# A change to a kernel

A Trainium2 kernel in raw Bass for eight cores. Each change is traced through the code before it is run; then its result is given, and at the end why.

## The inputs

From the reference program:

~~~python
D_MODEL = 1024
BATCH = 16
SEQ = 2048
DEPTH = 2
CHUNK = 64
N_MIXERS = 2
N_A = (DEPTH + 1) // 2
N_B = DEPTH // 2
CONV_W = 3
CONV_GROUPS = 16
HG_EXPAND = 128
HG_HEADS = D_MODEL // HG_EXPAND
HG_DV = D_MODEL // HG_HEADS
MEM_LEN = 256
X_HEADS = 4
X_HEAD_DIM = D_MODEL // X_HEADS
D_FF = ((8 * D_MODEL // 3 + 255) // 256) * 256
EPS = 1e-6
kernel_name = "hybrid_shortconv_hgrn2_memxattn"
def setup_inputs(seed: int = 0) -> dict:
    key = jax.random.key(seed)
    ks = jax.random.split(key, 24)
    d = D_MODEL
    def w(k, shape, fan_in):
        return jax.random.normal(k, shape, jnp.float32) * fan_in ** -0.5
    def gain(k, shape):
        return 1.0 + 0.02 * jax.random.normal(k, shape, jnp.float32)
    return {
        "x": jax.random.normal(ks[0], (BATCH, SEQ, d), jnp.float32),
        "mem": jax.random.normal(ks[1], (BATCH, MEM_LEN, d), jnp.float32),
        "norm_mix": gain(ks[2], (DEPTH, d)),
        "conv_w_in": w(ks[3], (N_A, d, 3 * d), d),
        "conv_w": w(ks[4], (N_A, CONV_W, d), CONV_W),
        "conv_w_out": w(ks[5], (N_A, d, d), d),
        "hgrn_w_in": w(ks[6], (N_B, d, 4 * d), d),
        "hgrn_w_out": w(ks[7], (N_B, d, d), d),
        "hgrn_norm": gain(ks[8], (N_B, d)),
        "hgrn_lb": 0.5 * jax.random.normal(ks[9], (DEPTH, d), jnp.float32),
        "norm_xattn": gain(ks[10], (DEPTH, d)),
        "norm_mem": gain(ks[11], (DEPTH, d)),
        "xattn_w_q": w(ks[12], (DEPTH, d, d), d),
        "xattn_w_kv": w(ks[13], (DEPTH, d, 2 * d), d),
        "xattn_w_o": w(ks[14], (DEPTH, d, d), d),
        "norm_ffn": gain(ks[15], (DEPTH, d)),
        "ffn_w_in": w(ks[16], (DEPTH, d, 2 * D_FF), d),
        "ffn_w_out": w(ks[17], (DEPTH, D_FF, d), D_FF),
        "final_norm": gain(ks[18], (d,)),
    }
~~~

## The kernel

This version passes the check below. Parts that the changes do not touch are left out, as marked.

~~~python
import numpy as np
from contextlib import ExitStack
import concourse.bass as bass
import concourse.mybir as mybir
from concourse.bass_utils import run_bass_kernel_spmd
F32 = mybir.dt.float32
BF16 = mybir.dt.bfloat16
U16 = mybir.dt.uint16
ALU = mybir.AluOpType
AF = mybir.ActivationFunctionType
AX = mybir.AxisListType
D = 1024
DFF = 2816
MEM = 256
EPS = 1e-6
NSLOT = 4
FFN_GROUPS = ((0, 8), (8, 8), (16, 6))
NU = 16
class Ledger:
    def __init__(self, nc, es, table):
        self.nc = nc
        self.es = es
        self.table = table
        self.count = {}
        self.at = {}
        self.bank = {}
        self.ends = {}
        self.sems = {}
    def sem(self, name):
        if name not in self.sems:
            self.sems[name] = self.es.enter_context(self.nc.semaphore("s_" + name))
        return self.sems[name]
    def inc(self, name, key, by=1):
        self.count[name] = self.count.get(name, 0) + by
        self.at[(name, key)] = self.count[name]
        return self.sem(name), by
    def value(self, name, key):
        return 1 if self.table is None else self.table.at[(name, key)]
    def bank_of(self, key):
        return 0 if self.table is None else self.table.bank[key]
    def end_of(self, k):
        return ("none", 0) if self.table is None else self.table.ends[k]
class Engine:
    def __init__(self, e, led):
        self.e = e
        self.led = led
        self.seen = {}
    def wait_ge(self, name, key):
        v = self.led.value(name, key)
        if v > self.seen.get(name, 0):
            self.seen[name] = v
            self.e.wait_ge(self.led.sem(name), v)
def ffn_pairs(gi):
    f0, nf = FFN_GROUPS[gi]
    return [f0 // 2 + q for q in range(nf // 2)]
# ... lines 56 to 78 left out
WEIGHTS = {n: i for i, n in enumerate(weight_blocks())}
def pack_weights(inputs):
    wp = np.zeros((len(WEIGHTS), 128, 8, 512), np.float32)
    for name, blocks in weight_blocks().items():
        j = WEIGHTS[name]
        for (wn, li, turned, r0, nkc, c0, ncol, dc) in blocks:
            w = inputs[wn][li].T if turned else inputs[wn][li]
            wp[j, :, :nkc, dc:dc + ncol] = w[r0:r0 + nkc * 128, c0:c0 + ncol].reshape(nkc, 128, ncol).transpose(1, 0, 2)
    return wp.reshape(len(WEIGHTS), 128, 8 * 512)
CST_NAMES = ["g_mix0", "g_xa0", "g_mem0", "g_ffn0", "g_mix1", "g_xa1", "g_mem1", "g_ffn1",
             "g_fin", "gn", "cw0", "cw1", "cw2", "lb0", "lb1"]
CST_OFF = {n: 8 * i for i, n in enumerate(CST_NAMES)}
NCST = 8 * len(CST_NAMES)
def _fm(v):
    return np.asarray(v, np.float32).reshape(8, 128).T
def pack_consts(inputs):
    parts = {"g_fin": inputs["final_norm"], "gn": inputs["hgrn_norm"][0],
             "lb0": inputs["hgrn_lb"][0], "lb1": inputs["hgrn_lb"][1]}
    for l in range(2):
        parts["g_mix%d" % l] = inputs["norm_mix"][l]
        parts["g_xa%d" % l] = inputs["norm_xattn"][l]
        parts["g_mem%d" % l] = inputs["norm_mem"][l]
        parts["g_ffn%d" % l] = inputs["norm_ffn"][l]
    for jj in range(3):
        parts["cw%d" % jj] = inputs["conv_w"][0][jj]
    return np.ascontiguousarray(np.concatenate([_fm(parts[n]) for n in CST_NAMES], axis=1))
def const_tables():
    s = np.arange(128)
    tri = (s[:, None] <= s[None, :]).astype(np.float32)
    return np.ascontiguousarray(np.concatenate([np.eye(128, dtype=np.float32), tri], axis=1))
def make_steps(NSEQ, NT):
    steps = []
    def add(kind, s, l, info, *uses):
        steps.append((kind, s, l, info, [(s, u) for u in uses]))
    def conv(s, m, tt):
        add("conv", s, 0, (m, tt), ("cin", m))
    def squares(s, l, name, tt, c0=0, c1=8):
        add("nsq", s, l, (name, tt, c0, c1))
    def sums(s, l, name, tt):
        add("nsum", s, l, (name, tt))
    def kv(l, k, d):
        add("kv", 0, l, (k, d), ("w" + k, l, d // 4))
    def hat(l, k, cb):
        add("hat", 0, l, (k, cb), ("wqT" if k == "k" else "wo", l, cb // 4))
    def out(s, l, name, p, nkc, tt):
        w = {"conv": ("cout", p), "xa": ("vhat", s, l, p)}.get(name) or ("fo", l, int(name[3:]), p)
        add("out", s, l, (name, p, nkc, tt), w)
    def closing_out(s, l, name, nkc, hook, first=None, ahead=False):
        for tt in range(NT):
            out(s, l, name, 0, nkc, tt)
            if tt == 0 and first is not None:
                add(first, s, l, None)
            if tt:
                sums(s, l, hook, tt - 1)
            early = ahead and tt in (1, 2)
            if early:
                squares(s + 1, 0, "mix0", tt - 1)
            else:
                squares(s, l, hook, tt, 0, 4)
            out(s, l, name, 1, nkc, tt)
            if early:
                sums(s + 1, 0, "mix0", tt - 1)
            squares(s, l, hook, tt, 0 if early else 4, 8)
    for s in range(NSEQ):
        if s == 0:
            squares(s, 0, "mix0", 0)
            sums(s, 0, "mix0", 0)
            conv(s, 0, 0)
            conv(s, 1, 0)
            squares(s, 0, "mix0", 1)
            sums(s, 0, "mix0", 1)
            conv(s, 0, 1)
            squares(s, 0, "mix0", 2)
            conv(s, 1, 1)
            sums(s, 0, "mix0", 2)
            conv(s, 2, 0)
            conv(s, 0, 2)
            conv(s, 1, 2)
# ... lines 157 to 232 left out
def emit(table, S, NSEQ):
    NT = S // 512
# ... lines 235 to 247 left out
    def piece_no(i, x=0):
        return place[steps[i][4][x]]
    nc = bass.Bass("TRN2", target_bir_lowering=False)
    xd = nc.dram_tensor("xT", [NSEQ, D, S], F32, kind="ExternalInput").ap()
    md = nc.dram_tensor("memT", [NSEQ, D, MEM], F32, kind="ExternalInput").ap()
    wpd = nc.dram_tensor("wp", [len(WEIGHTS), 128, 8 * 512], F32, kind="ExternalInput").ap()
    cstd = nc.dram_tensor("cst", [128, NCST], F32, kind="ExternalInput").ap()
    ctabd = nc.dram_tensor("ctab", [128, 256], F32, kind="ExternalInput").ap()
    od = nc.dram_tensor("outT", [NSEQ, D, S], F32, kind="ExternalOutput").ap()
    memd = nc.dram_tensor("memn1", [128, 8 * 512], BF16, kind="Internal").ap()
    hatd = nc.dram_tensor("hat", [2, 2, NSEQ, 2, 128, 8, 512], BF16, kind="Internal").ap()
    es = ExitStack()
    sb = lambda name, shape, dt: es.enter_context(nc.sbuf_tensor(name, shape, dt))
# ... lines 261 to 264 left out
    W = sb("work", [128, 46 * 256 + 16], F32)
    cst = sb("cst_sb", [128, NCST], F32)
    identb = sb("identb", [128, 128], BF16)
    onesb = sb("onesb", [128, 128], BF16)
# ... lines 269 to 276 left out
    PS = es.enter_context(nc.psum_tensor("ps", [128, 8 * 512], F32))
    led = Ledger(nc, es, table)
    inc = led.inc
    bank_of = led.bank_of
    def bank(b, n=1):
        return PS[:, b * 512:(b + n) * 512]
    def wf(k0, n):
        return W[:, int(k0 * 256):int(k0 * 256) + n]
    def wb(k0, n):
        return W[:, int(k0 * 256):int(k0 * 256) + n // 2].bitcast(BF16)
    def cc(name, c):
        o = CST_OFF[name] + c
        return cst[:, o:o + 1]
    def tsl(tt):
        return slice(tt * 512, (tt + 1) * 512)
    def nrm_early(key):
        return key[1] == "xa1" and key[2] < NT - 1
    def nrm_f_at(key):
        return (8 if nrm_early(key) else 36.0625) + 2 * (key[2] % 2)
    def nrm_q_at(key, c):
        if nrm_early(key):
            return 12 + c % 4
        return 40.0625 + c if c < 6 else (22 if key[1] in ("ffn0", "ffn1") else 34.0625) + c - 6
    def nrm_f(key):
        return wf(nrm_f_at(key), 512)
    def nrm_q(key, c):
        return wb(nrm_q_at(key, c), 512)
    MEMN_AT = (24, 0)
    STAGES = (2, 4)
    def memn(l, c, m0=0, n=512):
        if l == 1 and c >= 8:
            return aT[:, 6 + (c - 8) // 4, ((c - 8) % 4) * 512:((c - 8) % 4) * 512 + 512]
        return wb(MEMN_AT[l], 4096)[:, c * 512 + m0:c * 512 + m0 + n]
    def memraw(c):
        return wf(8, 4096)[:, c * 512:(c + 1) * 512]
    def kvT(d, m0, n):
        return wb(8, 4096)[:, d * 512 + m0:d * 512 + m0 + n]
    def stage(l, n):
        return wb(16 + 4 * (n % STAGES[l]), 2048)
    def hat_to(l, kv, n, h):
        if kv == "k":
            return stage(l, n).rearrange("p (s h m) -> p s h m", s=2, h=4)[:, :, h, :]
        return stage(l, n)[:, h * 512:(h + 1) * 512]
    def hat_from(l, kv, cb, h):
        ps = bank(bank_of(("hat", l, kv, cb, h)))
        return ps.rearrange("p (s m) -> p s m", s=2) if kv == "k" else ps
    def hat_no(kv, cb):
        return cb if kv == "k" else 8 + cb
    def xstage(tt, c):
        return wf(16 * tt, 4096)[:, c * 512:(c + 1) * 512]
    vcar = [wf(4, 514), wf(32, 514)]
    silu_buf = [wf(32, 512), wf(34, 512)]
    expP = [wb(24 + i, 512) for i in range(8)]
    hT_T = wf(0, 1024)
    h_qs = wf(4, 1024)
    h_L = wf(8, 1024)
    h_E = wf(12, 1024)
    h_v = [wb(16, 1024), wb(18, 1024)]
    h_q2 = [wb(20, 1024), wb(22, 1024)]
    h_k2 = wb(24, 1024)
    h_kT = wb(26, 1024)
    h_Am = wb(28, 1024)
    h_U = wf(30, 1024)
    h_Sd = wb(34, 1024)
    h_o2 = wb(36, 1024)
    h_y = wf(38, 1024)
    h_ri = wf(42, 1024)
    def blk(ap, i):
        return ap[:, i * 128:(i + 1) * 128]
    def half(ap, h):
        return ap[:, h * 512:(h + 1) * 512]
    def norm_src(key, c):
        s, name, tt = key
        if name == "mem":
            return memraw(c)
        if name == "mix0" and s > 0 and tt < 2:
            return xstage(tt, c)
        return xT[:, c, tsl(tt)]
    gname = {"mix0": "g_mix0", "mix1": "g_mix1", "xa0": "g_xa0", "xa1": "g_xa1", "ffn0": "g_ffn0",
             "ffn1": "g_ffn1", "fin": "g_fin"}
    def tensor_program(e):
        pe = Engine(e, led)
        ring = {"banks": list(range(8)), "n": 0, "freed": {}}
        def take(key, freed, b=None):
            if b is None:
                b = ring["banks"][ring["n"] % len(ring["banks"])]
                ring["n"] += 1
            if b in ring["freed"]:
                pe.wait_ge(*ring["freed"][b])
            ring["freed"][b] = freed
            led.bank[key] = b
            return bank(b)
        def piece(k):
            pe.wait_ge("slot%d" % (k % NSLOT), k)
            return slots[k % NSLOT]
        def norm_sums(key, b=None):
            ps = take(("nrm", key), ("nrm_ln", key), b)
            for c in range(8):
                pe.wait_ge("nrm_sq", (key, c))
                e.matmul(ps, lhsT=onesb[:], rhs=nrm_q(key, c), start=(c == 0),
                         stop=(c == 7)).then_inc(*inc("nrm_mm", (key, c)))
        def h_ready(s, ph, tt, kc):
            pe.wait_ge("nrm_h", ((s, ph, tt), kc))
        def conv(i, s, m, tt):
            slot = piece(piece_no(i))
            for sec in (2, 1, 0):
                freed = [("cv_a", (s, m, tt)), ("cv_v", (s, m, tt)), ("cv_u", (s, m, tt))][sec]
                ps = take(("conv", s, m, tt, sec), freed)
                for kc in range(8):
                    h_ready(s, "mix0", tt, kc)
                    mm = e.matmul(ps, lhsT=slot[:, kc, sec * 128:(sec + 1) * 128], rhs=hT[:, kc, tsl(tt)],
                                  start=(kc == 0), stop=(kc == 7))
                mm.then_inc(*inc("pe_conv", (s, m, tt, sec)))
            return "pe_conv", (s, m, tt, 0)
        def keys_values(i, l, kv, d):
            slot = piece(piece_no(i))
            j = d % 4
            if l == 0:
                pe.wait_ge("nrm_h", ((0, "mem", 0, 0), 7))
            else:
                pe.wait_ge("mld", 0)
            ps = take(("pkv", l, kv, d), ("pkv%d" % (d % 2), (l, kv, d)))
            for kc in range(8):
                mm = e.matmul(ps, lhsT=slot[:, kc, j * 128:(j + 1) * 128], rhs=memn(l, kc), start=(kc == 0), stop=(kc == 7))
            mm.then_inc(*inc("pe_pkv", (l, kv, d)))
            return "pe_pkv", (l, kv, d)
        def fold(i, l, kv, cb):
            slot = piece(piece_no(i))
            c = cb % 4
            for h in range(4):
                ps = take(("hat", l, kv, cb, h), ("hat%d" % (h % 2), (l, kv, cb, h)))
                for dk in range(2):
                    pe.wait_ge("pkv%d" % dk, (l, kv, 2 * h + dk))
                    if kv == "k":
                        mm = e.matmul(ps, lhsT=slot[:, 2 * h + dk, c * 128:(c + 1) * 128], rhs=kvT(2 * h + dk, 0, 512),
                                      start=(dk == 0), stop=(dk == 1))
                    else:
                        mm = e.matmul(ps, lhsT=kvT(2 * h + dk, c * 128, 128), rhs=slot[:, 2 * h + dk, :],
                                      start=(dk == 0), stop=(dk == 1))
                mm.then_inc(*inc("pe_hat", (l, kv, cb, h)))
            return "pe_hat", (l, kv, cb, 3)
        def out_tile(slot, s, l, name, p, nkc, tt):
            for mo in range(4):
                key = (s, l, name, p, tt, mo)
                ps = take(("out",) + key, ("o_x", key))
                for kc in range(nkc):
                    mm = e.matmul(ps, lhsT=slot[:, kc, mo * 128:(mo + 1) * 128], rhs=aT[:, kc, tsl(tt)],
                                  start=(kc == 0), stop=(kc == nkc - 1))
                mm.then_inc(*inc("pe_out", key))
        def out(i, s, l, info):
            name, p, nkc, tt = info
            slot = piece(piece_no(i))
            if name == "conv":
                pe.wait_ge("cv_a", (s, 7, tt))
            elif name == "xa":
                pe.wait_ge("sx_t", (s, l, 16 + 4 * tt + 3))
            else:
                pe.wait_ge("ff_a", (s, l, int(name[3:]), nkc - 1, tt))
            out_tile(slot, s, l, name, p, nkc, tt)
            return "pe_out", (s, l, name, p, tt, 3)
        def ffn_in(i, s, l, info):
            gi, lc0, tt = info
            slot = piece(piece_no(i))
            for l2 in range(2):
                key = (s, l, gi, lc0 + l2, tt)
                for ab in range(2):
                    ps = take(("ffn", key, ab), ("ff_s" if ab == 0 else "ff_a", key))
                    co = ab * 256 + l2 * 128
                    for kc in range(8):
                        h_ready(s, "ffn%d" % l, tt, kc)
                        mm = e.matmul(ps, lhsT=slot[:, kc, co:co + 128], rhs=hT[:, kc, tsl(tt)],
                                      start=(kc == 0), stop=(kc == 7))
                    mm.then_inc(*inc("pe_ffn", (key, ab)))
            return "pe_ffn", (key, 1)
        def turn(s, l, i):
            key = (s, l, i)
            ps = take(("tp", key), ("sx_t", key)).bitcast(BF16)
            pe.wait_ge("sx_n", key)
            for q in range(4):
                mm = e.transpose(blk(ps, q), blk(expP[i % 8], q), identb[:])
            mm.then_inc(*inc("pe_tp", key))
        def scores(st, s, l):
            for i in range(32):
# ... lines 460 to 463 left out
                for kc in range(8):
                    h_ready(s, "xa%d" % l, (i % 16) // 4, kc)
                    mm = e.matmul(ps, lhsT=hT[:, kc, i0:i0 + 128], rhs=slot[:, kc, :], start=(kc == 0), stop=(kc == 7))
                mm.then_inc(*inc("pe_sc", key))
                if i == 1:
                    norm_sums((s, "xa%d" % l, NT - 1))
# ... lines 470 to 473 left out
        def turns(s, l):
            for i in range(27, 32):
                turn(s, l, i)
        def hgrn(k0, s):
            def project(j, sec, h):
# ... lines 479 to 494 left out
                if h == 1:
                    mm.then_inc(*inc(name, (s, j)))
                    if tt == 3 and sec in (1, 3):
                        led.ends[k0 + 2 * g + sec // 2] = (name, (s, j))
            def turn_k(n):
                ps = take(("kT", s, n), ("d_kT", (s, n)), 4).bitcast(BF16)
                pe.wait_ge("d_k", (s, n))
                for b in range(4):
                    for h in range(2):
                        mm = e.transpose(blk(ps, 2 * b + h), blk(h_k2, 4 * h + b), identb[:])
                mm.then_inc(*inc("h_kT", (s, n)))
            def attend(n, h):
                ps = take(("A", s, n, h), ("d_m", (s, n, h)), 5 + h)
                pe.wait_ge("d_q", (s, n))
                for b in range(4):
                    c0 = (4 * h + b) * 128
                    mm = e.matmul(ps[:, b * 128 + 64:b * 128 + 128], lhsT=h_k2[:, c0:c0 + 128],
                                  rhs=h_q2[n % 2][:, c0 + 64:c0 + 128], start=(b == 0), stop=(b == 3))
                    if b == 0:
                        for x in range(4):
                            c1 = (4 * h + x) * 128
                            e.matmul(ps[0:64, x * 128:x * 128 + 64], lhsT=h_k2[:, c1:c1 + 64],
                                     rhs=h_q2[n % 2][:, c1:c1 + 64], start=False, stop=False)
                mm.then_inc(*inc("h_A", (s, n, h)))
            def outer(n, h):
                ps = take(("P", s, n, h), ("d_U", (s, n, h, 3)), 7 - h)
                pe.wait_ge("d_kT", (s, n))
                pe.wait_ge("a_v", (s, n))
                for b in range(4):
                    mm = e.matmul(blk(ps, b), lhsT=blk(h_kT, 2 * b + h), rhs=blk(h_v[n % 2], 2 * b + h),
                                  start=(b == 0), stop=(b == 3))
                mm.then_inc(*inc("h_P", (s, n, h)))
            def square_sums(n):
                pe.wait_ge("a_sq", (s, n))
                for h in range(2):
                    ps = take(("ss", s, n, h), ("a_rl", (s, n)), 4 + h)
                    mm = e.matmul(ps, lhsT=onesb[:], rhs=half(h_o2, h), start=True, stop=True)
                mm.then_inc(*inc("h_ss", (s, n)))
            def close(n):
                tt = n % 4
                for h in range(2):
                    ps = take(("O", s, n, h), ("d_y", (s, n)), 6 + h)
                    pe.wait_ge("d_m", (s, n, h))
                    for b in range(4):
                        mm = e.matmul(blk(ps, b), lhsT=blk(h_v[n % 2], 2 * b + h), rhs=blk(h_Am, 4 * h + b),
                                      start=(b == 0), stop=False)
                    for b in range(4):
                        if tt == 0 and b == 0:
                            continue
                        pe.wait_ge("p_Sd", (s, n, h, b))
                        mm = e.matmul(blk(ps, b), lhsT=blk(h_Sd, 4 * h + b), rhs=blk(h_q2[n % 2], 4 * h + b),
                                      start=False, stop=(b == 3))
                mm.then_inc(*inc("h_O", (s, n)))
            for j in range(NU):
                project(j, 0, 0)
# ... lines 550 to 572 left out
            n = NU - 1
            pe.wait_ge("d_f", (s, 12))
            out_tile(sl[0], s, 1, "hgrn", 0, 8, 0)
            turn_k(n)
# ... lines 577 to 581 left out
            square_sums(n - 1)
            pe.wait_ge("d_f", (s, 13))
            out_tile(sl[0], s, 1, "hgrn", 0, 8, 1)
            close(n)
            out_tile(sl[1], s, 1, "hgrn", 1, 8, 1)
            norm_sums((s, "xa1", 0))
            square_sums(n)
            pe.wait_ge("d_f", (s, 14))
            out_tile(sl[0], s, 1, "hgrn", 0, 8, 2)
            out_tile(sl[1], s, 1, "hgrn", 1, 8, 2)
            norm_sums((s, "xa1", 1))
            pe.wait_ge("d_f", (s, 15))
            out_tile(sl[0], s, 1, "hgrn", 0, 8, 3)
            led.ends[k0 + 8] = ("pe_out", (s, 1, "hgrn", 0, 3, 3))
# ... lines 596 to 598 left out
            ring["banks"] = list(range(8))
        pe.wait_ge("setup", 0)
        for i, (kind, s, l, info, _) in enumerate(steps):
            end = None
# ... lines 603 to 623 left out
    def scalar_program(e):
        act = Engine(e, led)
        chain = {}
        def norm_ready(key, c):
            s, name, tt = key
            if name == "mix0":
                if s > 0 and tt < 2:
                    act.wait_ge("xs%d" % tt, s)
                else:
                    act.wait_ge("xi%d_%d" % (tt, c // 2), s)
            elif name == "mem":
                act.wait_ge("mem", 0)
            else:
                stage_of = {"xa0": (0, "conv"), "xa1": (1, "hgrn"), "ffn0": (0, "xa"), "ffn1": (1, "xa"),
                            "mix1": (0, "ffn2"), "fin": (1, "ffn2")}[name]
                act.wait_ge("o_x", (s,) + stage_of + (c // 4, tt, c % 4))
        def norm_squares(key, cs):
            if key[1] == "xa1" and key[2] == NT - 1:
                act.wait_ge("d_f", (key[0], NU - 1))
            for c in cs:
                norm_ready(key, c)
                at = nrm_q_at(key, c)
                if at in chain:
                    act.wait_ge(*chain[at])
                chain[at] = ("nrm_mm", (key, c))
                e.activation(out=nrm_q(key, c), in_=norm_src(key, c), func=AF.Square).then_inc(*inc("nrm_sq", (key, c)))
        def norm_root(key):
            act.wait_ge("nrm_mm", (key, 7))
            at = nrm_f_at(key)
            if at in chain:
                act.wait_ge(*chain[at])
            chain[at] = ("nrm_h", ((0, "mem", 0, 1) if key[1] == "mem" else key, 7))
            r = nrm_f(key)
            e.activation(out=r, in_=bank(bank_of(("nrm", key))), func=AF.Ln, bias=EPS, scale=1.0 / D).then_inc(*inc("nrm_ln", key))
            act.wait_ge("nrm_ln", key)
            e.activation(out=r, in_=r, func=AF.Exp, scale=-0.5).then_inc(*inc("nrm_r", key))
        state = {"conv": [], "ffn": []}
        def conv(s, m, tt):
            k = (s, m, tt)
            done = state["conv"]
            two = done[-2] if len(done) > 1 else None
# ... lines 665 to 668 left out
            if two is not None:
                act.wait_ge("cv_a", two)
            e.activation(out=uz, in_=bank(bank_of(("conv",) + k + (2,))), func=AF.Copy).then_inc(*inc("cv_u", k))
            if tt > 0:
                act.wait_ge("cv_c", (s, m, tt - 1))
                e.activation(out=vb[:, 0:2], in_=car[:, 2 * m:2 * m + 2], func=AF.Copy).then_inc(*inc("cv_h", k))
            act.wait_ge("cv_v", k)
            e.activation(out=uz, in_=vb[:, 2:514], func=AF.Copy, scale=cc("cw2", m)).then_inc(*inc("cv_z2", k))
            if tt + 1 < NT:
                if tt > 0:
                    act.wait_ge("cv_h", k)
                e.activation(out=car[:, 2 * m:2 * m + 2], in_=vb[:, 512:514], func=AF.Copy).then_inc(*inc("cv_c", k))
        def keys_values(l, kv, d):
            if d % 2 == 0:
                act.wait_ge("pe_pkv", (l, kv, d))
                e.activation(out=kvT(d, 0, 512), in_=bank(bank_of(("pkv", l, kv, d))), func=AF.Copy).then_inc(*inc("pkv0", (l, kv, d)))
        def fold(l, kv, cb):
            n = hat_no(kv, cb)
            if n >= STAGES[l]:
                act.wait_ge("st%d" % (n % STAGES[l]), (l, n - STAGES[l]))
            for h in (0, 2):
                act.wait_ge("pe_hat", (l, kv, cb, h))
                e.activation(out=hat_to(l, kv, n, h), in_=hat_from(l, kv, cb, h), func=AF.Copy,
                             scale=1.0 / 16.0 if kv == "k" else 1.0).then_inc(*inc("hat0", (l, kv, cb, h)))
        def ffn_in(s, l, info):
            gi, lc0, tt = info
            for l2 in range(2):
                key = (s, l, gi, lc0 + l2, tt)
                done = state["ffn"]
                act.wait_ge("pe_ffn", (key, 0))
                if len(done) >= 2:
                    act.wait_ge("ff_a", done[-2])
                done.append(key)
                e.activation(out=silu_buf[l2], in_=bank(bank_of(("ffn", key, 0))), func=AF.Silu).then_inc(*inc("ff_s", key))
        def scores(s, l):
            norm_root((s, "xa%d" % l, NT - 1))
# ... lines 705 to 715 left out
        def hgrn(s):
            def exps(n):
                act.wait_ge("d_an", (s, n))
                if n >= 1:
                    act.wait_ge("d_k", (s, n - 1))
                e.activation(out=h_E, in_=h_L, func=AF.Exp, scale=-1.0).then_inc(*inc("a_en", (s, n)))
                e.activation(out=dco[:, 8 * (n % 2):8 * (n % 2) + 8], in_=dl[:], func=AF.Exp).then_inc(*inc("a_d", (s, n)))
                act.wait_ge("a_en", (s, n))
                e.activation(out=h_L, in_=h_L, func=AF.Exp).then_inc(*inc("a_eb", (s, n)))
            def gates(j):
                g, tt = j // 4, j % 4
                act.wait_ge("h_f", (s, j))
                if j >= 1:
                    act.wait_ge("d_k", (s, j - 1))
                e.activation(out=hT_T, in_=bank(0, 2), func=AF.Tanh, scale=0.5).then_inc(*inc("a_T", (s, j)))
                act.wait_ge("h_q", (s, j))
                if j >= 1:
                    act.wait_ge("d_q", (s, j - 1))
                e.activation(out=h_qs, in_=bank(2, 2), func=AF.Silu).then_inc(*inc("a_qs", (s, j)))
                act.wait_ge("h_g", (s, j))
                e.activation(out=aT[:, 2 * g:2 * g + 2, tsl(tt)], in_=bank(0, 2).rearrange("p (h t) -> p h t", h=2),
                             func=AF.Silu).then_inc(*inc("a_og", (s, j)))
            def logs(j):
                g = j // 4
                act.wait_ge("a_T", (s, j))
                for h in range(2):
                    c = 2 * g + h
                    last = e.activation(out=half(h_L, h), in_=half(hT_T, h), func=AF.Ln, scale=lbt[:, c:c + 1], bias=lbt[:, 8 + c:9 + c])
                last.then_inc(*inc("a_ln", (s, j)))
            def values(j):
                act.wait_ge("h_v", (s, j))
                e.activation(out=h_v[j % 2], in_=bank(2, 2), func=AF.Copy).then_inc(*inc("a_v", (s, j)))
            def roots(n):
                act.wait_ge("h_ss", (s, n))
                if n >= 1:
                    act.wait_ge("d_f", (s, n - 1))
                e.activation(out=h_ri, in_=bank(4, 2), func=AF.Ln, bias=EPS, scale=1.0 / 128.0).then_inc(*inc("a_rl", (s, n)))
                act.wait_ge("a_rl", (s, n))
                e.activation(out=h_ri, in_=h_ri, func=AF.Exp, scale=-0.5).then_inc(*inc("a_r", (s, n)))
            def squares(n):
                act.wait_ge("h_O", (s, n))
                e.activation(out=h_o2, in_=bank(6, 2), func=AF.Square).then_inc(*inc("a_sq", (s, n)))
            if s == 0:
                for n in range(12, 16):
# ... lines 760 to 785 left out
        for kind, s, l, info, _ in steps:
# ... lines 787 to 796 left out
            elif kind == "lb":
                act.wait_ge("lb_d", 0)
                e.activation(out=lbt[:, 16:24], in_=lbt[:, 24:32], func=AF.Sigmoid).then_inc(*inc("lb_s", 0))
            elif kind == "ffn_in":
                ffn_in(s, l, info)
            elif kind == "scores":
                scores(s, l)
            elif kind == "hgrn":
                hgrn(s)
    def vector_program(e):
        dve = Engine(e, led)
        def norm_apply(key, cs=range(8)):
            s, name, tt = key
            dst = xT if name == "fin" else hT
            dve.wait_ge("nrm_r", key)
            for c in cs:
                e.scalar_tensor_tensor(out=dst[:, c, tsl(tt)], in0=norm_src(key, c), scalar=cc(gname[name], c), in1=nrm_f(key),
                                       op0=ALU.mult, op1=ALU.mult).then_inc(*inc("nrm_h", (key, c)))
        def memory_apply(l, c0):
            key = (0, "mem", 0)
            dve.wait_ge("nrm_r", key)
            for c in range(c0, c0 + 4):
                e.scalar_tensor_tensor(out=memn(l, c + 8 * l), in0=memraw(c), scalar=cc("g_mem%d" % l, c), in1=nrm_f(key),
                                       op0=ALU.mult, op1=ALU.mult).then_inc(*inc("nrm_h", (key + (l,), c)))
        state = {"conv": []}
        def conv(s, m, tt):
            k = (s, m, tt)
            done = state["conv"]
            two = done[-2] if len(done) > 1 else None
            i = len(done) % 2
            done.append(k)
            vb, uz = vcar[i], wf(2 * i, 512)
            if two is not None:
                dve.wait_ge("cv_z2", two)
# ... lines 831 to 842 left out
                dve.wait_ge("cv_h", k)
            e.scalar_tensor_tensor(out=uz, in0=vb[:, 1:513], scalar=cc("cw1", m), in1=uz, op0=ALU.mult,
                                   op1=ALU.add).then_inc(*inc("cv_z1", k))
            dve.wait_ge("cv_z1", k)
            e.scalar_tensor_tensor(out=uz, in0=vb[:, 0:512], scalar=cc("cw0", m), in1=uz, op0=ALU.mult,
                                   op1=ALU.add).then_inc(*inc("cv_z0", k))
            dve.wait_ge("cv_z0", k)
            dve.wait_ge("pe_conv", k + (0,))
            if s == 0 and m == 6:
                dve.wait_ge("mst", 0)
            e.tensor_tensor(out=aT[:, m, tsl(tt)], in0=bank(bank_of(("conv",) + k + (0,))), in1=uz,
                            op=ALU.mult).then_inc(*inc("cv_a", k))
        def keys_values(l, kv, d):
            if d % 2:
                dve.wait_ge("pe_pkv", (l, kv, d))
                e.tensor_copy(out=kvT(d, 0, 512), in_=bank(bank_of(("pkv", l, kv, d)))).then_inc(*inc("pkv1", (l, kv, d)))
        def fold(l, kv, cb):
            n = hat_no(kv, cb)
            if n >= STAGES[l]:
                dve.wait_ge("st%d" % (n % STAGES[l]), (l, n - STAGES[l]))
            for h in (1, 3):
                dve.wait_ge("pe_hat", (l, kv, cb, h))
                e.tensor_scalar(out=hat_to(l, kv, n, h), in0=hat_from(l, kv, cb, h), scalar1=1.0 / 16.0 if kv == "k" else 1.0,
                                scalar2=None, op0=ALU.mult).then_inc(*inc("hat1", (l, kv, cb, h)))
        def add_tile(s, l, name, p, tt):
            for mo in range(4):
                key = (s, l, name, p, tt, mo)
                dve.wait_ge("pe_out", key)
                ca = p * 4 + mo
                if name == "conv":
                    dve.wait_ge("xi%d_%d" % (tt, ca // 2), s)
                e.tensor_tensor(out=xT[:, ca, tsl(tt)], in0=bank(bank_of(("out",) + key)), in1=xT[:, ca, tsl(tt)],
                                op=ALU.add).then_inc(*inc("o_x", key))
        def ffn_in(s, l, info):
            gi, lc0, tt = info
            for l2 in range(2):
                key = (s, l, gi, lc0 + l2, tt)
                dve.wait_ge("pe_ffn", (key, 1))
                dve.wait_ge("ff_s", key)
                e.tensor_tensor(out=aT[:, lc0 + l2, tsl(tt)], in0=bank(bank_of(("ffn", key, 1))), in1=silu_buf[l2],
                                op=ALU.mult).then_inc(*inc("ff_a", key))
        def place_turned(s, l, i):
            key = (s, l, i)
            p, i0 = i // 16, (i % 16) * 128
            dve.wait_ge("pe_tp", key)
            e.tensor_copy(out=aT[:, 4 * p:4 * p + 4, i0:i0 + 128],
                          in_=bank(bank_of(("tp", key))).bitcast(BF16)[:, 0:512].rearrange("p (c t) -> p c t", c=4)).then_inc(*inc("sx_t", key))
        def scores(s, l):
            def top(i):
                key = (s, l, i)
                dve.wait_ge("pe_sc", key)
                if i >= 8:
                    dve.wait_ge("sx_e", (s, l, i - 8))
                e.tensor_reduce(out=sml[:, 6 * (i % 8):6 * (i % 8) + 2], in_=bank(bank_of(("sc", key))).rearrange("p (h m) -> p h m", h=2),
                                axis=AX.X, op=ALU.max, negate=True).then_inc(*inc("sx_m", key))
            def weigh(i):
                key = (s, l, i)
                c0 = 6 * (i % 8)
                dve.wait_ge("sx_e", key)
                e.reciprocal(out=sml[:, c0 + 4:c0 + 6], in_=sml[:, c0 + 2:c0 + 4]).then_inc(*inc("sx_r", key))
                dve.wait_ge("sx_r", key)
                for hh in range(2):
                    pr = expP[i % 8][:, hh * 256:(hh + 1) * 256]
                    last = e.tensor_scalar(out=pr, in0=pr, scalar1=sml[:, c0 + 4 + hh:c0 + 5 + hh], scalar2=None, op0=ALU.mult)
                last.then_inc(*inc("sx_n", key))
# ... lines 908 to 916 left out
        def turns(s, l):
            for i in range(27, 32):
                place_turned(s, l, i)
        def hgrn(s):
            if s == 0:
                for n in range(12, 16):
                    dve.wait_ge("st%d" % (n % 4), (1, n))
            e.memset(wf(28, 512), 0.0).then_inc(*inc("d_z", s))
            mid4 = mid[:].rearrange("p (h b) -> p h b", h=2)
            dl4 = dl[:].rearrange("p (h b) -> p h b", h=2)
# ... lines 927 to 947 left out
            def finish(n):
                g = n // 4
                tt = n % 4
                dve.wait_ge("a_sq", (s, n))
                dve.wait_ge("a_og", (s, n))
                if n >= 1:
                    dve.wait_ge("d_f", (s, n - 1))
                for h in range(2):
                    last = e.scalar_tensor_tensor(out=half(h_y, h), in0=bank(6 + h), scalar=cc("gn", 2 * g + h),
                                                  in1=aT[:, 2 * g + h, tsl(tt)], op0=ALU.mult, op1=ALU.mult)
                last.then_inc(*inc("d_y", (s, n)))
            def closing(n):
                g, tt = n // 4, n % 4
                dve.wait_ge("d_y", (s, n))
                dve.wait_ge("a_r", (s, n))
                e.tensor_tensor(out=aT[:, 2 * g:2 * g + 2, tsl(tt)], in0=h_y.rearrange("p (h t) -> p h t", h=2),
                                in1=h_ri.rearrange("p (h t) -> p h t", h=2), op=ALU.mult).then_inc(*inc("d_f", (s, n)))
            def decay(n):
                g = n // 4
                dve.wait_ge("a_en", (s, n))
                dve.wait_ge("a_T", (s, n))
                e.scalar_tensor_tensor(out=h_k2, in0=hT_T, scalar=1.0, in1=h_E, op0=ALU.subtract, op1=ALU.mult).then_inc(*inc("d_k", (s, n)))
                dve.wait_ge("a_eb", (s, n))
                dve.wait_ge("a_qs", (s, n))
                for h in range(2):
                    c = 2 * g + h
                    last = e.scalar_tensor_tensor(out=half(h_q2[n % 2], h), in0=half(h_qs, h), scalar=lbt[:, 16 + c:17 + c],
                                                  in1=half(h_L, h), op0=ALU.mult, op1=ALU.mult)
                last.then_inc(*inc("d_q", (s, n)))
            def turned(n):
                dve.wait_ge("h_kT", (s, n))
                e.tensor_copy(out=h_kT, in_=bank(4).bitcast(BF16)).then_inc(*inc("d_kT", (s, n)))
            def masks(n):
                dve.wait_ge("d_z", s)
                m4 = maskb[:].bitcast(U16).unsqueeze(1).to_broadcast([128, 4, 128])
                if n >= 1:
                    dve.wait_ge("h_O", (s, n - 1))
                for h in range(2):
                    dve.wait_ge("h_A", (s, n, h))
                    e.copy_predicated(half(h_Am, h).rearrange("p (b t) -> p b t", b=4), m4,
                                      bank(5 + h).rearrange("p (b t) -> p b t", b=4)).then_inc(*inc("d_m", (s, n, h)))
            def states(n):
                tt = n % 4
                if tt > 0:
                    dve.wait_ge("a_d", (s, n))
                for h in range(2):
                    dve.wait_ge("h_P", (s, n, h))
                    ps = bank(7 - h)
                    for b in range(4):
# ... lines 997 to 1008 left out
                        e.scalar_tensor_tensor(out=u, in0=before, scalar=dco[:, dc:dc + 1], in1=blk(ps, b), op0=ALU.mult,
                                               op1=ALU.add).then_inc(*inc("d_U", (s, n, h, b)))
            for j in range(NU):
                if j >= 3:
# ... lines 1013 to 1044 left out
        e.memset(dl[:], 0.0)
        e.memset(onesb[:], 1.0).then_inc(*inc("setup", 0))
        dve.wait_ge("cst0", 0)
        def tables():
            dve.wait_ge("cst1", 0)
            e.tensor_copy(out=identb[:], in_=wf(28, 128))
            e.tensor_copy(out=maskb[:], in_=wf(28.5, 128))
        def bounds():
            o0, o1 = CST_OFF["lb0"], CST_OFF["lb1"]
            e.tensor_tensor(out=lbt[:, 24:32], in0=cst[:, o0:o0 + 8], in1=cst[:, o1:o1 + 8], op=ALU.subtract).then_inc(*inc("lb_d", 0))
            dve.wait_ge("lb_s", 0)
            e.tensor_scalar(out=lbt[:, 0:8], in0=lbt[:, 16:24], scalar1=0.5, scalar2=None, op0=ALU.mult)
            e.tensor_scalar(out=lbt[:, 8:16], in0=lbt[:, 16:24], scalar1=-0.5, scalar2=1.0, op0=ALU.mult, op1=ALU.add).then_inc(*inc("lb_1", 0))
            dve.wait_ge("lb_1", 0)
            e.tensor_scalar(out=lbt[:, 16:24], in0=lbt[:, 16:24], scalar1=-0.5, scalar2=None, op0=ALU.mult).then_inc(*inc("lb_2", 0))
        for kind, s, l, info, _ in steps:
            if kind == "conv":
                conv(s, *info)
            elif kind == "kv":
                keys_values(l, *info)
            elif kind == "hat":
                fold(l, *info)
            elif kind == "memap":
                memory_apply(l, *info)
            elif kind == "nsum" and info[0] != "mem":
                norm_apply((s,) + info)
                if (s,) + info == (0, "mix0", 0):
                    tables()
            elif kind == "lb":
                bounds()
            elif kind == "out":
                name, p, _, tt = info
                add_tile(s, l, name, p, tt)
            elif kind == "ffn_in":
                ffn_in(s, l, info)
            elif kind == "scores":
                scores(s, l)
            elif kind == "turns":
                turns(s, l)
            elif kind == "hgrn":
                hgrn(s)
    def gpsimd_program(e):
        pool = Engine(e, led)
        state = {"issued": 0}
        def fetch(upto):
            while state["issued"] < min(upto, len(stream)):
# ... lines 1091 to 1095 left out
                if name[0] in ("khat", "vhat"):
                    kv, l = name[0][0], name[2]
                    for x in range(STAGES[l]):
                        n = hat_no(kv, 8 - STAGES[l] + x)
                        pool.wait_ge("st%d" % (n % STAGES[l]), (l, n))
                    src = hatd[0 if kv == "k" else 1, name[2], name[1], name[3]]
                    dma = e.dma_start(out=slot[:], in_=src)
# ... lines 1103 to 1105 left out
                else:
                    dma = e.dma_start(out=slot[:].rearrange("p a b -> p (a b)"), in_=wpd[WEIGHTS[name]])
                dma.then_inc(*inc("slot%d" % (k % NSLOT), k, 16))
                state["issued"] += 1
        def hgrn(k0, s):
# ... lines 1111 to 1135 left out
        for i, (kind, s, _, _, _) in enumerate(steps):
# ... lines 1137 to 1140 left out
    def sync_program(e):
        sp = Engine(e, led)
        def load_x(s, tt):
            for cp in range(4):
                e.dma_start(out=xT[:, 2 * cp:2 * cp + 2, tsl(tt)],
                            in_=xd[s, cp * 256:(cp + 1) * 256, tsl(tt)].rearrange("(c p) t -> p c t", p=128)).then_inc(*inc("xi%d_%d" % (tt, cp), s, 16))
        def store_hat(l, kv, cb):
# ... lines 1148 to 1154 left out
                                in_=stage(l, n)[:, s * 1024:(s + 1) * 1024].rearrange("p (g m) -> p g m", g=2)).then_inc(*inc(st, (l, n), 16))
            else:
                p, c = cb // 4, cb % 4
                dst = hatd[1, l, c // 2, p].rearrange("p (h x) m -> p h x m", x=2)[:, :, c % 2, :]
                e.dma_start(out=dst, in_=stage(l, n).rearrange("p (h m) -> p h m", h=4)).then_inc(*inc(st, (l, n), 16))
        e.dma_start(out=cst[:], in_=cstd).then_inc(*inc("cst0", 0, 16))
        load_x(0, 0)
        e.dma_start(out=wf(28, 256), in_=ctabd).then_inc(*inc("cst1", 0, 16))
        sp.wait_ge("slot1", 1)
        load_x(0, 1)
        load_x(0, 2)
        sp.wait_ge("slot2", 2)
        load_x(0, 3)
        sp.wait_ge("slot3", 3)
        for s in range(NSEQ):
            e.dma_start(out=wf(8, 4096).rearrange("p (c m) -> p c m", c=8)[:, :, s * MEM:(s + 1) * MEM],
                        in_=md[s].rearrange("(c p) m -> p c m", p=128)).then_inc(*inc("mem", 0, 16))
        for kind, s, l, info, _ in steps:
            if kind == "memap" and (l, info) == (1, (4,)):
                sp.wait_ge("nrm_h", ((0, "mem", 0, 1), 7))
                e.dma_start(out=memd, in_=aT[:, 6:8, :].rearrange("p a t -> p (a t)")).then_inc(*inc("mst", 0, 16))
            elif kind == "hat":
                store_hat(l, *info)
            elif kind == "nsum" and s == 0 and info == ("ffn0", NT - 1):
                sp.wait_ge("mst", 0)
                sp.wait_ge("cv_a", (0, 7, NT - 1))
                e.dma_start(out=wb(MEMN_AT[1], 4096), in_=memd).then_inc(*inc("mld", 0, 16))
            elif kind == "nsum" and info == ("ffn1", NT - 1) and s + 1 < NSEQ:
                sp.wait_ge("nrm_h", ((s, "ffn1", NT - 1), 7))
                for tt in range(2):
                    e.dma_start(out=wf(16 * tt, 4096).rearrange("p (c t) -> p c t", c=8),
                                in_=xd[s + 1, :, tsl(tt)].rearrange("(c p) t -> p c t", p=128)).then_inc(*inc("xs%d" % tt, s + 1, 16))
            elif kind == "nsum" and info[0] == "fin":
# ... lines 1188 to 1191 left out
                for cp in range(4):
                    sp.wait_ge("nrm_h", ((s, "fin", tt), 2 * cp + 1))
                    e.dma_start(out=od[s, cp * 256:(cp + 1) * 256, tsl(tt)].rearrange("(c p) t -> p c t", p=128),
                                in_=xT[:, 2 * cp:2 * cp + 2, tsl(tt)]).then_inc(*inc("out%d" % tt, (s, cp), 16))
# ... lines 1196 to 1199 left out
        for tt in range(NT):
# ... lines 1201 to 1209 left out
def build_program(S, NSEQ):
    _, counted = emit(None, S, NSEQ)
    return emit(counted, S, NSEQ)[0]
_CACHE = {}
def kernel(**inputs):
    inputs = {k: np.asarray(v) for k, v in inputs.items()}
    x = inputs["x"]
    B, S, _ = x.shape
# ... lines 1218 to 1235 left out
~~~

## The check

Each version is built for the chip and then run in the instruction-level simulator with its race detector on. The run must end, and the outputs must be finite and agree with the reference within bounds. A version can fail by a data race, a semaphore race, a deadlock, NaN or inf, wrong values, a read of memory that it has not written, or a refusal by the build. The simulator fills memory that was never written with NaN and refuses most reads of bytes that still belong to an earlier tile.

## Change 1, to the kernel above

~~~diff
--- before.py
+++ after.py
@@ -135,10 +135,14 @@
                 squares(s + 1, 0, "mix0", tt - 1)
             else:
                 squares(s, l, hook, tt, 0, 4)
+                if hook != "xa0":
+                    add("nadd", s, l, (hook, tt))
             out(s, l, name, 1, nkc, tt)
             if early:
                 sums(s + 1, 0, "mix0", tt - 1)
-            squares(s, l, hook, tt, 0 if early else 4, 8)
+                squares(s, l, hook, tt, 0, 4)
+                add("nadd", s, l, (hook, tt))
+            squares(s, l, hook, tt, 4, 8)
     for s in range(NSEQ):
         if s == 0:
             squares(s, 0, "mix0", 0)
@@ -296,23 +300,32 @@
     def nrm_q_at(key, c):
         if nrm_early(key):
             return 12 + c % 4
+        if nrm_paired(key):
+            lo = 21 if key[1] in ("ffn0", "ffn1") else 33.0625
+            return {"sum": 44.0625, 4: 45.0625, 5: lo + 1, 6: lo + 2, 7: lo}[c]
         return 40.0625 + c if c < 6 else (22 if key[1] in ("ffn0", "ffn1") else 34.0625) + c - 6
+    def nrm_paired(key):
+        return key[1] in ("ffn0", "ffn1", "mix1", "fin")
+    def nrm_part(key, i):
+        return wf(40.0625 + 2 * i, 512)
     def nrm_f(key):
         return wf(nrm_f_at(key), 512)
     def nrm_q(key, c):
         return wb(nrm_q_at(key, c), 512)
-    MEMN_AT = (24, 0)
+    MEMN_AT = (24.0625, 0)
+    KVT_AT = (8.0625, 8)
+    STAGE_AT = (16.0625, 16)
     STAGES = (2, 4)
     def memn(l, c, m0=0, n=512):
         if l == 1 and c >= 8:
             return aT[:, 6 + (c - 8) // 4, ((c - 8) % 4) * 512:((c - 8) % 4) * 512 + 512]
         return wb(MEMN_AT[l], 4096)[:, c * 512 + m0:c * 512 + m0 + n]
     def memraw(c):
-        return wf(8, 4096)[:, c * 512:(c + 1) * 512]
-    def kvT(d, m0, n):
-        return wb(8, 4096)[:, d * 512 + m0:d * 512 + m0 + n]
+        return wf(8.0625, 4096)[:, c * 512:(c + 1) * 512]
+    def kvT(l, d, m0, n):
+        return wb(KVT_AT[l], 4096)[:, d * 512 + m0:d * 512 + m0 + n]
     def stage(l, n):
-        return wb(16 + 4 * (n % STAGES[l]), 2048)
+        return wb(STAGE_AT[l] + 4 * (n % STAGES[l]), 2048)
     def hat_to(l, kv, n, h):
         if kv == "k":
             return stage(l, n).rearrange("p (s h m) -> p s h m", s=2, h=4)[:, :, h, :]
@@ -324,7 +337,7 @@
         return cb if kv == "k" else 8 + cb
     def xstage(tt, c):
         return wf(16 * tt, 4096)[:, c * 512:(c + 1) * 512]
-    vcar = [wf(4, 514), wf(32, 514)]
+    vcar = [W[:, 1024 + 514 * i:1024 + 514 * (i + 1)] for i in range(2)]
     silu_buf = [wf(32, 512), wf(34, 512)]
     expP = [wb(24 + i, 512) for i in range(8)]
     hT_T = wf(0, 1024)
@@ -371,9 +384,12 @@
             return slots[k % NSLOT]
         def norm_sums(key, b=None):
             ps = take(("nrm", key), ("nrm_ln", key), b)
-            for c in range(8):
-                pe.wait_ge("nrm_sq", (key, c))
-                e.matmul(ps, lhsT=onesb[:], rhs=nrm_q(key, c), start=(c == 0),
+            for c in (("sum", 4, 5, 6, 7) if nrm_paired(key) else range(8)):
+                if c == "sum":
+                    pe.wait_ge("nrm_add", (key, 3))
+                else:
+                    pe.wait_ge("nrm_sq", (key, c))
+                e.matmul(ps, lhsT=onesb[:], rhs=nrm_q(key, c), start=(c in ("sum", 0)),
                          stop=(c == 7)).then_inc(*inc("nrm_mm", (key, c)))
         def h_ready(s, ph, tt, kc):
             pe.wait_ge("nrm_h", ((s, ph, tt), kc))
@@ -408,10 +424,10 @@
                 for dk in range(2):
                     pe.wait_ge("pkv%d" % dk, (l, kv, 2 * h + dk))
                     if kv == "k":
-                        mm = e.matmul(ps, lhsT=slot[:, 2 * h + dk, c * 128:(c + 1) * 128], rhs=kvT(2 * h + dk, 0, 512),
+                        mm = e.matmul(ps, lhsT=slot[:, 2 * h + dk, c * 128:(c + 1) * 128], rhs=kvT(l, 2 * h + dk, 0, 512),
                                       start=(dk == 0), stop=(dk == 1))
                     else:
-                        mm = e.matmul(ps, lhsT=kvT(2 * h + dk, c * 128, 128), rhs=slot[:, 2 * h + dk, :],
+                        mm = e.matmul(ps, lhsT=kvT(l, 2 * h + dk, c * 128, 128), rhs=slot[:, 2 * h + dk, :],
                                       start=(dk == 0), stop=(dk == 1))
                 mm.then_inc(*inc("pe_hat", (l, kv, cb, h)))
             return "pe_hat", (l, kv, cb, 3)
@@ -637,16 +653,25 @@
                 stage_of = {"xa0": (0, "conv"), "xa1": (1, "hgrn"), "ffn0": (0, "xa"), "ffn1": (1, "xa"),
                             "mix1": (0, "ffn2"), "fin": (1, "ffn2")}[name]
                 act.wait_ge("o_x", (s,) + stage_of + (c // 4, tt, c % 4))
+        def claim(at, freed):
+            if at in chain:
+                act.wait_ge(*chain[at])
+            chain[at] = freed
         def norm_squares(key, cs):
             if key[1] == "xa1" and key[2] == NT - 1:
                 act.wait_ge("d_f", (key[0], NU - 1))
             for c in cs:
                 norm_ready(key, c)
-                at = nrm_q_at(key, c)
-                if at in chain:
-                    act.wait_ge(*chain[at])
-                chain[at] = ("nrm_mm", (key, c))
-                e.activation(out=nrm_q(key, c), in_=norm_src(key, c), func=AF.Square).then_inc(*inc("nrm_sq", (key, c)))
+                if nrm_paired(key) and c < 4:
+                    if c == 0:
+                        claim(44.0625, ("nrm_mm", (key, "sum")))
+                    for at in (0, 1):
+                        claim(40.0625 + 2 * (c > 0) + at, ("nrm_add", (key, max(c, 1) if c else 3)))
+                    dst = nrm_part(key, int(c > 0))
+                else:
+                    claim(nrm_q_at(key, c), ("nrm_mm", (key, c)))
+                    dst = nrm_q(key, c)
+                e.activation(out=dst, in_=norm_src(key, c), func=AF.Square).then_inc(*inc("nrm_sq", (key, c)))
         def norm_root(key):
             act.wait_ge("nrm_mm", (key, 7))
             at = nrm_f_at(key)
@@ -681,7 +706,7 @@
         def keys_values(l, kv, d):
             if d % 2 == 0:
                 act.wait_ge("pe_pkv", (l, kv, d))
-                e.activation(out=kvT(d, 0, 512), in_=bank(bank_of(("pkv", l, kv, d))), func=AF.Copy).then_inc(*inc("pkv0", (l, kv, d)))
+                e.activation(out=kvT(l, d, 0, 512), in_=bank(bank_of(("pkv", l, kv, d))), func=AF.Copy).then_inc(*inc("pkv0", (l, kv, d)))
         def fold(l, kv, cb):
             n = hat_no(kv, cb)
             if n >= STAGES[l]:
@@ -812,6 +837,13 @@
             for c in cs:
                 e.scalar_tensor_tensor(out=dst[:, c, tsl(tt)], in0=norm_src(key, c), scalar=cc(gname[name], c), in1=nrm_f(key),
                                        op0=ALU.mult, op1=ALU.mult).then_inc(*inc("nrm_h", (key, c)))
+        def norm_add(key):
+            for i in range(1, 4):
+                dve.wait_ge("nrm_sq", (key, i))
+                if i > 1:
+                    dve.wait_ge("nrm_add", (key, i - 1))
+                e.tensor_tensor(out=nrm_q(key, "sum") if i == 3 else nrm_part(key, 0), in0=nrm_part(key, 0), in1=nrm_part(key, 1),
+                                op=ALU.add).then_inc(*inc("nrm_add", (key, i)))
         def memory_apply(l, c0):
             key = (0, "mem", 0)
             dve.wait_ge("nrm_r", key)
@@ -855,7 +887,7 @@
         def keys_values(l, kv, d):
             if d % 2:
                 dve.wait_ge("pe_pkv", (l, kv, d))
-                e.tensor_copy(out=kvT(d, 0, 512), in_=bank(bank_of(("pkv", l, kv, d)))).then_inc(*inc("pkv1", (l, kv, d)))
+                e.tensor_copy(out=kvT(l, d, 0, 512), in_=bank(bank_of(("pkv", l, kv, d)))).then_inc(*inc("pkv1", (l, kv, d)))
         def fold(l, kv, cb):
             n = hat_no(kv, cb)
             if n >= STAGES[l]:
@@ -1070,6 +1102,8 @@
                 norm_apply((s,) + info)
                 if (s,) + info == (0, "mix0", 0):
                     tables()
+            elif kind == "nadd":
+                norm_add((s,) + info)
             elif kind == "lb":
                 bounds()
             elif kind == "out":
@@ -1167,7 +1201,7 @@
         load_x(0, 3)
         sp.wait_ge("slot3", 3)
         for s in range(NSEQ):
-            e.dma_start(out=wf(8, 4096).rearrange("p (c m) -> p c m", c=8)[:, :, s * MEM:(s + 1) * MEM],
+            e.dma_start(out=wf(8.0625, 4096).rearrange("p (c m) -> p c m", c=8)[:, :, s * MEM:(s + 1) * MEM],
                         in_=md[s].rearrange("(c p) m -> p c m", p=128)).then_inc(*inc("mem", 0, 16))
         for kind, s, l, info, _ in steps:
             if kind == "memap" and (l, info) == (1, (4,)):
~~~

### Trace

1. The diff, hunk by hunk.
 - `make_steps`: adds `nadd` steps after squares 0..3 unless the hook is `xa0`; in the early case fin's squares 0..3 come after out p1.
 - Layout helpers: `nrm_paired`, `nrm_part` at 40.0625 and 42.0625, "sum" at 44.0625, chunk 4 at 45.0625, chunks 5 to 7 from `lo`. memn(0), layer-0 kvT, layer-0 stages and memraw all move up by 0.0625 units (16 floats).
 - `vcar`: both buffers now sit together from float 1024.
 - `norm_sums`: five matmuls for paired keys.
 - `fold`, `keys_values`: kvT takes `l`.
 - `claim`, `norm_squares`: new chain entries for the parts.
 - `norm_add` on the Vector engine plus its dispatch; mem DMA at 8.0625.

2. Arithmetic of the new norm. Square c=0 goes to part 0 and c=1 to part 1. Add 1 waits `nrm_sq` 1 (which covers 0) and writes part 0. c=2 claims 42.0625 and waits `nrm_add` 1; add 2 waits `nrm_sq` 2 and add 1. c=3 waits add 2; add 3 writes the bf16 "sum". PE waits add 3, then runs sum, 4, 5, 6, 7 with `start=(c in ("sum", 0))`, true only on "sum", and `stop` at 7. All eight squares are counted once. The adds take two fp32 SBUF tensors, legal for the Vector engine, and each result is waited on before its next read. Correct values.

3. Reuse of the parts. Chain keys are exact binary fractions, so 40.0625, 41.0625, 42.0625, 43.0625, 44.0625 and 45.0625 match the keys that mix0 and xa use for c=0..5. c=0 claims both halves of part 0 until add 3; "sum" is claimed until its matmul. Does DVE overwrite "sum" while PE reads the last one? Scalar waits that matmul before square 0, and DVE waits square 1. Ordered by `claim(44.0625, ...)`.

4. Can this block? For ffn0 tt=1: Scalar runs root(tt=0), then squares 0..3, and stalls at c=2 until add 1. DVE does out p0 of tt=1, norm_apply(tt=0), then nadd; its needs are the root, already before the squares, and squares 0 and 1. PE ran sums(tt=0) after out p0. In the early fin case at tt=1, mix0's squares wait on fin tt=0's adds and matmuls, both earlier steps; mix0's sums precede fin's square 0 in the list. At tt=3 the ordinary branch applies. No cycle among the printed parts.

5. Chunks 5 to 7. For mix1 and fin: 7 at 33.0625, 5 at 34.0625, 6 at 35.0625 to 36.0625, where `nrm_f` begins. 33.0625 overlaps silu_buf[0] (32 to 34) and silu_buf[1] (from 34). Their last reads are `ff_a` on DVE, ahead of the `o_x` that square 7 waits for on a strict FIFO engine. It also touches h_U (30 to 34), but DVE passes the mix1 norm, hence its matmuls, before writing h_U. For ffn: 21, 22, 23, all below expP at 24. Chunk 4 ends at 46.0625, exactly 46*256+16 floats. In bounds.

6. `vcar`: floats 1024 to 1538 and 1538 to 2052, ending at 8.0156; memraw starts at float 2064. For a later sequence they lie in xstage(0), read by DVE's norm_apply before conv. The memn1 reload over 0 to 8 waits `cv_a` (0, 7, NT-1), which follows the last conv's reads. The tail 8 to 8.0156 meets layer-1 kvT only much later. No conflict shows, although part of conv is left out.

7. The shifted layer-0 buffers. memraw is 8.0625 to 24.0625, memn(0) 24.0625 to 32.0625, kvT 8.0625 to 16.0625. Stage slot 0 is 16.0625 to 20.0625 and slot 1 is 20.0625 to 24.0625. Formerly slot 1 ended exactly at 24. `expP = [wb(24 + i, 512) ...]` puts expP[0] at 24 to 25 and did not move. So the last 16 floats of stage slot 1 (the last 32 bf16 columns of h=3 for a v hat) are now the first 32 columns of expP[0].

8. Is the overlap ordered? Slot 1 holds odd n, the last being n = 8+7 = 15. It is written by Scalar (h=0, 2) and DVE (h=1, 3), then read by a store DMA that bumps `st1` by 16 under key (0, 15). The writes precede scores: Scalar's weights follow DVE's `sx_m`, itself after DVE's folds. The DMA read needs a wait on `st1` for n=15 before Scalar writes expP[0] at i=0.

9. Who waits on that? In `fetch`, `n = hat_no(kv, 8 - STAGES[l] + x)`: a khat piece waits n=6 and 7, a vhat piece n=14 and 15. Scores multiply by khat, and vhat is named only by the xa `out` step, so stream order by first use puts vhat later. The chain to the first exp is st1 n=7, khat slot, `pe_sc`, `sx_m`, exp. It contains no n=15.
 The later n=13 store is covered for the reuse of the slot by `n - STAGES[l]`; nothing reuses slot 1 after n=15. The explicit `st` waits at the head of DVE's hgrn concern layer 1 only.

10. Could something else close it? Scalar's fold waits only for older stores. SP queues further DMAs, but the Trainium skill (DMA: Bandwidth & Descriptors) states that completion is not FIFO per issuing engine and that the completion semaphore is the ordering available. PE order after fold n=15 covers its matmuls, not the DMA read of SBUF. Parts of scores, fetch and store_hat are left out, so an unseen wait there remains possible; in the earlier layout stage 0 and expP shared no byte, so none was needed.

11. Another overlap: ffn0's 21 to 24 against stage slot 1 comes after vhat is loaded, which needs n=14 and 15, so it is ordered by the pool's waits. memn(0)'s end at 32.0625 meets silu_buf[0], written after PE has long passed the layer-0 kv matmuls and signalled later ones.

12. Weighing. The new norm arithmetic, its claims and its step order close. What stays open is the store DMA of layer-0 hat n=15 reading units 24 to 24.0625 while Scalar's first layer-0 scores write expP[0] there, with no printed semaphore between them. The forecast is a data race in SBUF. The left-out lines keep some chance of a pass.

Verdict before the run: it fails with a data race (chance of passing: 32 in 100).

### Result

The version failed with a data race.

~~~text
RaceCondition: Single-core race (core 0)
WRITE(work) without proper synchronization with prior op READ(work) that updates s_st1 to 192, but this WRITE only waited on s_st1 >= 176. The prior op is SDMA packets on HWDGE queue of SP (qSPDynamicHW) engines 0,1,2,3,4,5,6,7,8,9,10,11,12,13,14,15 (#44 on engine 0).
Prior Instruction I-34182 :  SP DMACopy out=[dt.bfloat16@hat_set+5767680:[[1024, 512], [1, 1], [1, 512]]] in=[dt.bfloat16@work_set+10272:[[23584, 128], [512, 4], [1, 512]]] queue=qSPDynamicHW mode=Copy oob_is_err=True cce_op=AluOpType.bypass single_packet=False ant_dge_precooked=False  update:S[s_st1]+=16
Current Instruction I-22675 : ACT Activation out=[dt.bfloat16@work_set+12288:[[23584, 128], [1, 256]], dt.float32@sml_set+2:[[48, 128], [1, 1]]] in=[dt.float32@ps_set:[[4096, 128], [1, 256]], dt.float32@sml_set:[[48, 128], [1, 1]], 1, 0] func=ActivationFunctionType.Exp 
~~~

## Trying a fix

Step 8 found this: `s_st1` 192 is the store of layer-0 n=15 (bf16 10272 to 12319), Scalar's 176 is n=13, waited in `fold`, and the write at 12288 is `expP[0]`. `STAGE_AT` 16.0625 set it off. Scalar must wait for `("st1", (0, 15))` before its first exponential.

~~~diff
--- before.py
+++ after.py
@@ -727,4 +727,6 @@
                 e.activation(out=silu_buf[l2], in_=bank(bank_of(("ffn", key, 0))), func=AF.Silu).then_inc(*inc("ff_s", key))
         def scores(s, l):
+            if l == 0:
+                act.wait_ge("st1", (0, 15))
             norm_root((s, "xa%d" % l, NT - 1))
             for i in range(32):
~~~

Count 192 means every packet of the last layer-0 store has read slot 1. Scalar has already folded n=15 in its order, so the store needs nothing from `scores`, and no cycle appears. Layer-1 stores follow this wait through Scalar's folds, so their increments stay ordered. No space moves. The remaining risk is another overlap of the shifted units or of `vcar` that this first race hid. Chance of passing: 85 in 100.

The patched version passed the check.

The run confirms that waiting for `st1` n=15 removes the reported race and that no other fault shows behind it; the patched version was not run on a chip. The patch cures the fault and keeps the whole change. It gives up the overlap of that store with Scalar's `norm_root`, which does not touch `expP`; just before the first layer-0 exponential would also do. The position of the layer-0 stores rested partly on left-out lines, and the run bears it out.

## Why change 1 failed

An engine may rewrite bytes that a DMA reads when its write is ordered after that DMA's full completion count, by its own wait or through a wait on another engine. The Trainium skill (DMA: Bandwidth & Descriptors) gives that count as the sign that the DMA is done. Before the change slot 1 ended where `expP[0]` begins, so the disjoint bytes protected these lines and no wait was needed. On a chip a late store could read exponentials into the stored v hat. That corruption is possible, not certain, and not run.

The trace in hindsight. Steps 7 to 9 decided it, and their finding holds. Step 9's "nothing reuses slot 1 after n=15" is false as worded: layer 1's `stage(1, 1)` covers units 20 to 24, and step 11 itself names ffn0's squares at 21 to 24. The finding does not depend on it. Step 8's Scalar order and step 10 rested partly on `scores`, `fetch` and `store_hat`, parts of which are left out; the result settles step 10's doubt about an unseen wait. The patched version supports the simulator-side closures of steps 2 to 6 and step 11, but proves nothing about the chip.

To carry over. When a change shifts some views of a hand-placed SBUF buffer, compare each new range with every other view, moved or not. Where two now overlap, find what orders the later write after every earlier access there. For an engine's write after a DMA's read, a wait for the DMA's full count does it, on the writing engine or on one that it follows.
